# A change to a kernel

A Trainium2 kernel in raw Bass. Each change is traced through the code before it is run; then its result is given, and at the end why.

## The inputs

From the reference program:

~~~python
D_MODEL = 2048
BATCH = 1
SEQ = 256
DEPTH = 1
CHUNK = 64
Q_BLOCK = 128
N_BRANCH = 3
D_RNN = D_MODEL // 2
N_RNN_BLOCKS = 8
RNN_BLOCK = D_RNN // N_RNN_BLOCKS
CONV_WIDTH = 4
LRU_C = 8.0
N_HEADS = 8
HEAD_DIM = 128
D_ATTN = N_HEADS * HEAD_DIM
D_POOL = D_MODEL // 2
POOL_WINDOWS = (2, 4, 8, 16)
N_POOL_GROUPS = 4
POOL_GROUP = D_POOL // N_POOL_GROUPS
D_FF = ((-(-8 * D_MODEL // 3) + 255) // 256) * 256
NORM_EPS = 1e-6
IN_SIZES = (D_RNN, D_RNN, D_ATTN, D_ATTN, D_ATTN, N_HEADS, D_POOL, N_BRANCH * D_MODEL)
D_IN = D_RNN * 2 + D_ATTN * 3 + N_HEADS + D_POOL + N_BRANCH * D_MODEL
MIX_DIM = D_MODEL
RWKV_HEAD = 64
RWKV_DIM = MIX_DIM // 2
RWKV_HEADS = RWKV_DIM // RWKV_HEAD
RWKV_DECAY_LORA = max(32, int(round(1.8 * RWKV_DIM ** 0.5 / 32)) * 32)
RWKV_AAA_LORA = max(32, int(round(1.8 * RWKV_DIM ** 0.5 / 32)) * 32)
RWKV_MV_LORA = max(32, int(round(0.6 * RWKV_DIM ** 0.5 / 32)) * 32)
RWKV_GN_EPS = RWKV_HEAD * 1e-5
RWKV_L2_EPS = 1e-12
GDN_HEAD = 128
def setup_inputs(seed=0):
    out = dict(first_inputs(seed))
    for name, value in second_inputs(seed + 1).items():
        if name != "x":
            out[name + "_2"] = value
    return out
def setup_inputs(seed=0):
    import zlib
    import numpy as np
    out = dict(_drawn_inputs(seed))
    spreads = {}
    factors = {'b_rg': 37.67,
     'b_ig': 23.467,
     'rwkv_w_up_2': 8.0,
     'rwkv_a0_2': 3.591,
     'rwkv_k_k_2': 11.164,
     'rwkv_k_a_2': 2.701,
     'rwkv_r_k_2': 3.451,
     'rwkv_ln_w_2': 2.86,
     'rwkv_ln_b_2': 8.0,
     'gdn_norm_w_2': 3.067}
    for name, (base, spread) in spreads.items():
        noise = np.random.default_rng([zlib.crc32(name.encode()), seed]).standard_normal(out[name].shape)
        drawn = base * np.exp(spread * noise) if base else spread * noise
        out[name] = __import__('jax').numpy.asarray(drawn.astype(out[name].dtype))
    for name, factor in factors.items():
        out[name] = (out[name] * factor).astype(out[name].dtype)
    return out
~~~

## The kernel

This version passes the check below. Parts that the changes do not touch are left out, as marked.

~~~python
from contextlib import ExitStack
import concourse.bass as bass
from concourse import mybir
F32 = mybir.dt.float32
F32R = mybir.dt.float32r
ALU = mybir.AluOpType
ACT = mybir.ActivationFunctionType
AX_X = mybir.AxisListType.X
P = 128
T = 256
D = 2048
KT = D // P
NT = 8
H = 8
# ... lines 15 to 18 left out
KB = 1024
# ... lines 20 to 24 left out
        self.strips, self.bodies, self.sources = strips, bodies, sources
        ring, hi = self.ring, self.hi
        self.per = sum(n for n, _ in strips)
        self.base = before.base + before.per * before.bodies if before else 0
# ... lines 29 to 33 left out
        at = 0
# ... lines 35 to 47 left out
def build(nc, a, out):
    ctx = ExitStack()
    with ctx:
        base = -(-nc.sbuf_base // 64) * 64
        RING, XO, HHO, HLO, HO = base, base + 48 * KB, base + 64 * KB, base + 80 * KB, base + 96 * KB
        WO = base + 112 * KB
        CO = WO + 80 * KB
        used = {}
        def at(name, shape, off, dt=F32):
            return nc.alloc_sbuf_tensor_at(name, shape, dt, offset=off)
        const_at = [CO]
        def const(name, shape, dt=F32):
            n = 4
            for s in shape[1:]:
                n *= s
            t = at(name, shape, const_at[0], dt)
            const_at[0] += -(-n // 32) * 32
            assert const_at[0] <= nc.sbuf_usable_end, name
            return t
# ... lines 67 to 69 left out
        def bank(b):
            return psum[:, b, :]
# ... lines 72 to 82 left out
        U = {0: at("u_in", [P, KT, T], HO), 1: at("u_ffn", [P, KT, T], WO + 32 * KB)}
# ... lines 84 to 91 left out
        TO = WO + 48 * KB
# ... lines 93 to 101 left out
        gated_sum = at("gated_sum", [P, 2, CN], TO + 24 * KB)
        Fh = at("ffn_hi", [P, FT, T], HO, F32R)
        Fl = at("ffn_lo", [P, FT, T], HO + FT * KB, F32R)
# ... lines 105 to 113 stand in the diff
        ssq = const("sum_squares", [P, 2, 4])
        ssq2 = const("sum_squares_gained", [P, 2, 4])
        rcol, rcol1 = const("rstd_col", [P, 2]), const("rstd_col_final1", [P, 2])
        lam8 = const("lam8", [P, NT])
# ... lines 118 to 130 stand in the diff
        w_rg = at("w_rg_s", [P, NT, P], WO + 24 * KB)
# ... lines 132 to 138 stand in the diff
        groups = [[("g_mix", 16), ("conv_w", 32), ("conv_b", 8), ("b_rg", 8), ("b_ig", 8), ("lru_lambda", 8),
# ... lines 140 to 144 left out
        for g in groups:
            spans.append((ncols, sum(k for _, k in g)))
            for n, k in g:
                col[n] = ncols
# ... lines 149 to 157 stand in the diff
                                                     chunk_masks[:, 7, :], chunk_masks[:, 8, :])
# ... lines 159 to 164 stand in the diff
        CH = 64
# ... lines 166 to 182 left out
        kk, rw_tmp, bonus = slot("kk", HO), slot("rw_scratch", HO + 8 * KB), slot("bonus", HHO + 8 * KB)
# ... lines 184 to 196 left out
        y_rw = Vw
# ... lines 198 to 204 stand in the diff
        GU = (16, 64)
        x_gc, xt_gc = slot("gd_x_chunks", TO + 4 * KB, GU), slot("gd_xt_chunks", R2, GU)
# ... lines 207 to 212 left out
        o_g, o_sq = slot("gd_o", HO + 8 * KB), slot("gd_o_sq", TO)
# ... lines 214 to 219 left out
        def bc(m, n):
            return m[:].unsqueeze(1).to_broadcast([P, n, P])
# ... lines 222 to 235 stand in the diff
# ... lines 236 to 238 left out
        def step(name):
            e, k = step_of[name]
            made[e] += 1
            assert made[e] == k, name
            return step_sem[e]
        def at_step(name):
            e, k = step_of[name]
            return step_sem[e], k
        sems = {}
        def S(name):
            if name not in sems:
                sems[name] = sem(name)
            return sems[name]
# ... lines 252 to 254 left out
        par_landed = sem("params_landed")
# ... lines 256 to 263 left out
        ffn_silu, ffn_up, ffn_turned, rows_read, col_ready = (
# ... lines 265 to 267 left out
        mw_landed, mix_tables = sem("mixer_weights_landed"), sem("mixer_tables_built")
# ... lines 269 to 274 left out
        f_rows = sem("f_rows")
# ... lines 276 to 334 left out
            def settle(ins):
                n[0] += 1
                ins.then_inc(chain[name], 1)
                e.wait_ge(chain[name], n[0])
            return settle
        def loops(e, g, body, last=None):
# ... lines 341 to 349 left out
        def _(sp):
# ... lines 351 to 356 left out
            for g, tile in zip(groups, rows):
                r = 0
                for n, k in g:
# ... lines 360 to 365 left out
                    elif n == "rwkv_mu_2":
                        sp.dma_start(tile[r + 26:r + 27, 0:32], src[26 * P:3360].rearrange("(r c) -> r c", r=1)).then_inc(par_landed, 16)
                        sp.dma_start(tile[r:r + 26, :], src[0:26 * P].rearrange("(r c) -> r c", c=P)).then_inc(par_landed, 16)
# ... lines 369 to 372 left out
                    sp.dma_start(tile[r:r + k, :], src).then_inc(par_landed, 16)
# ... lines 374 to 380 stand in the diff
            def load(g, i, j0=0, j1=None):
                for j, src in list(enumerate(g.sources(i)))[j0:j1]:
                    wait(sp, chunks_used, g.chunk(i, j) - g.ring + 1)
                    sp.dma_start(raw[j % g.ring][:], src).then_inc(landed[j % g.ring], 16)
            def loads(g, last=None):
                loops(sp, g, lambda i: load(g, i), last)
            load(in1, 0, j0=4)
# ... lines 388 to 394 stand in the diff
# ... lines 395 to 398 left out
            sp.dma_start(gain_row[:], a["g_final"].unsqueeze(0).to_broadcast([P, D])).then_inc(gain_landed, 16)
# ... lines 400 to 439 left out
        def _(gp):
# ... lines 441 to 446 stand in the diff
                             pattern=[[-1, P]], channel_multiplier=1).then_inc(consts, 1)
            gp.affine_select(out=causal[:], in_=causal[:], compare_op=ALU.is_ge, fill=NEG, base=0,
                             pattern=[[-1, P]], channel_multiplier=1).then_inc(consts, 1)
# ... lines 450 to 452 left out
            for g, w in enumerate((2, 4, 8, 16)):
                for t in range(w - 1):
                    last = gp.memset(recip_cnt[:, g, t:t + 1], 1.0 / (t + 1))
            last.then_inc(mix_tables, 1)
# ... lines 457 to 473 stand in the diff
# ... lines 474 to 491 left out
            gp.wait_ge(chunks_used, dn1.end)
# ... lines 493 to 498 stand in the diff
            gp.wait_ge(S("rw_gram"), 20)
            gp.memset(state[:], 0.0).then_inc(S("rw_state"), 1)
            for half in range(2):
                hs = slice(4 * half, 4 * half + 4)
                for o, g, base, cm in ((0, x_g, -1, 1), (1, aqk, 0, -1)):
                    v = g[:].rearrange("p (c h) n -> p c h n", c=2)[:, :, hs, :]
                    gp.wait_ge(S("gd_gam"), 2 * half + o + 1)
                    gp.affine_select(out=v, in_=v, compare_op=ALU.is_ge, fill=0.0, base=base, pattern=[[0, 2], [0, 4], [-cm, P]],
                                     channel_multiplier=cm).then_inc(S("gd_gam_masked"), 1)
# ... lines 508 to 511 left out
        def _(pe):
# ... lines 513 to 520 left out
            tr(bank(0)[:, 0:KT], g_rows[:], ident[0:KT, 0:KT]).then_inc(g_turned, 1)
            def first_turn(q):
                pe.wait_ge(x_piece[q], 16)
                wait(pe, n_u, q - 1)
# ... lines 525 to 531 stand in the diff
# ... lines 532 to 677 left out
# ... lines 678 to 684 stand in the diff
# ... lines 685 to 730 left out
# ... lines 731 to 736 stand in the diff
                wait(pe, sc_exp, h - 1)
                s = bank(4 + h % 2)
                for t in range(2):
# ... lines 740 to 747 stand in the diff
# ... lines 748 to 808 left out
            def sums_of_heads(o, cols, src):
# ... lines 810 to 818 stand in the diff
                for n in range(n0, n1):
                    last = mm(bank(b0 + (n - n0) // 2)[:, (n % 2) * T:(n % 2 + 1) * T], m[:], src[:, n, :], start=(n % 2 == 0),
                              stop=True, skip_group_check=True)
                return last
            def token_scalars():
                pe.wait_ge(*at_step("g_out"))
                pe.wait_ge(*at_step("gd_cum"))
                pe.wait_ge(*at_step("gd_beta"))
                once = ident[0:2 * H, 0:2 * H].rearrange("p (h r) -> p h r", r=2)[:, :, 0]
                for c in range(2):
                    tk = slice(c * P, (c + 1) * P)
# ... lines 830 to 833 left out
            def in2_body(i):
                j = 0
                for s in range(2):
                    wait(pe, strips_out, in2.strip(i, s) - 1)
                    for c in range(4):
# ... lines 839 to 857 left out
                        if i == 3 and j == 0:
# ... lines 859 to 868 stand in the diff
                            head_sums(rw_tmp, 4, head_ones).then_inc(step("rk_sum"), 1)
# ... lines 870 to 881 stand in the diff
                tk = slice(cp * P, (cp + 1) * P)
# ... lines 883 to 939 left out
            for k in range(5):
# ... lines 941 to 947 left out
# ... lines 948 to 954 stand in the diff
                        tk = slice(c * P, (c + 1) * P)
# ... lines 956 to 1047 left out
            for k in range(5):
# ... lines 1049 to 1054 left out
                elif k == 2:
# ... lines 1056 to 1062 stand in the diff
                        tk = slice(c * P, (c + 1) * P)
# ... lines 1064 to 1071 left out
                    turn_v(0)
# ... lines 1073 to 1084 stand in the diff
                    for h in range(H):
                        last = mm(bank(2 + h // 4)[:, (h % 4) * P:(h % 4 + 1) * P], sel[:, h * P:(h + 1) * P], gb[:, P:T],
                                  start=(h % 4 == 0), stop=True, skip_group_check=True)
                    last.then_inc(step("gd_eg"), 1)
            for b in range(2):
                pe.wait_ge(S("gd_x_out"), 10 + b + 1)
# ... lines 1091 to 1127 left out
            def outputs():
                pe.wait_ge(S("gd_vn"), 1)
                for h in range(H):
# ... lines 1131 to 1134 left out
                    last = mm(b[:, o + P:o + T], v_new[:, h, :], aqk[:, 8 + h, :], start=False, stop=True, skip_group_check=True)
# ... lines 1136 to 1146 stand in the diff
# ... lines 1147 to 1149 left out
        def _(act):
# ... lines 1151 to 1388 left out
            act.wait_ge(*at_step("kk"))
            A(rw_tmp[:], kk[:], ACT.Square).then_inc(step("kk_sq"), 1)
# ... lines 1391 to 1395 left out
# ... lines 1396 to 1402 stand in the diff
            A(kk[:], cum[:], ACT.Exp).then_inc(step("e_plus"), 1)
# ... lines 1404 to 1410 left out
# ... lines 1411 to 1417 stand in the diff
# ... lines 1418 to 1420 left out
            for cp in range(2):
                for m, dst in enumerate((at_tok, bt_tok)):
                    act.wait_ge(S("rw_tok"), 4 * cp + m + 1)
                    A(dst[:, cp, :], psum[:, 2 * m:2 * m + 2, :].rearrange("p b n -> p (b n)"), ACT.Copy).then_inc(S("rw_ab_tok_out"), 1)
# ... lines 1425 to 1479 left out
            for m in range(4):
# ... lines 1481 to 1487 stand in the diff
# ... lines 1488 to 1491 left out
            act.wait_ge(S("gd_xt_made"), 1)
# ... lines 1493 to 1503 left out
            for b in range(4):
# ... lines 1505 to 1511 stand in the diff
# ... lines 1512 to 1526 left out
        def _(dve):
# ... lines 1528 to 1586 left out
            def softplus_series(tmp, w2, res):
                settle(V.tensor_scalar(res, w2, 1.0 / 17, None, ALU.mult))
                for m in range(15, 1, -2):
                    settle(V.scalar_tensor_tensor(res, res, 1.0 / m, w2, ALU.add, ALU.mult))
                settle(V.scalar_tensor_tensor(res, res, 1.0, tmp, ALU.add, ALU.mult))
# ... lines 1592 to 1597 left out
            def softplus_end(z, tmp, res):
                settle(V.tensor_scalar(tmp, z, 0.0, None, ALU.max))
                settle(V.scalar_tensor_tensor(res, res, 2.0, tmp, ALU.mult, ALU.add))
            def softplus(n, z, e, tmp, w2, res, meanwhile=None):
# ... lines 1602 to 1604 left out
# ... lines 1605 to 1610 stand in the diff
                    V.tensor_tensor(dst[:, bass.ds(i * 8 + s * 4, 4), :], pair(s % 2), rstds(), ALU.mult).then_inc(strips_out, 1)
# ... lines 1612 to 1634 left out
            def pool_level(w, src, dst, n0):
                V.tensor_tensor(dst[:, n0:, w:], src[:, n0:, w:], src[:, n0:, 0:T - w], ALU.add)
                settle(V.tensor_copy(dst[:, n0:, 0:w], src[:, n0:, 0:w]))
            pin = proj[:, 5 * NT:6 * NT, :]
# ... lines 1639 to 1652 stand in the diff
            chunks(in1, 0, 7, 8)
# ... lines 1654 to 1660 stand in the diff
# ... lines 1661 to 1730 left out
            V.tensor_tensor(t1b[:], t1b[:], ry, ALU.mult).then_inc(step("rnn_out"), 1)
# ... lines 1732 to 1740 stand in the diff
            V.tensor_tensor(yl[0][:], t1b[:], yh[0][:].bitcast(F32), ALU.subtract).then_inc(y_ready, 1)
# ... lines 1742 to 1752 stand in the diff
# ... lines 1753 to 1949 left out
            V.tensor_scalar(gn[0][:], row_sums[:], dtb[:], None, ALU.add).then_inc(step("ab_out"), 1)
            V.tensor_copy(lp[:, 0:2, :], bank(6).rearrange("p (k n) -> p k n", k=2))
            V.tensor_copy(lp[0:32, 2, :], bank(7)[0:32, 0:T]).then_inc(step("lora_out"), 1)
# ... lines 1953 to 1978 left out
            shifted(0).then_inc(step("r_shifted"), 1)
            chunks(in2, 2, 3, 4)
            dve.wait_ge(*at_step("gd_expA"))
            settle(V.tensor_scalar(gn[5][:], gn[4][:], alog[:], -1.0, ALU.mult, ALU.mult))
            for c in range(2):
                tk = slice(c * P, (c + 1) * P)
                last = V.tensor_tensor_scan(row_sums[:, tk], ones8[:, tk], gn[5][:, tk], 0.0, ALU.mult, ALU.add)
            settle(last)
            V.tensor_scalar(gn[7][:, 0:P], ones8[:, 0:P], row_sums[:, P - 1:P], None, ALU.mult)
            V.tensor_scalar(gn[5][:], row_sums[:], -1.0, None, ALU.mult).then_inc(step("gd_cum"), 1)
            dve.wait_ge(*at_step("ld_out"))
            settle(V.tensor_scalar(ld[:], ld[:], -0.6065306597126334, None, ALU.mult))
# ... lines 1991 to 1993 left out
            dve.wait_ge(*at_step("reset_built"))
# ... lines 1995 to 2001 left out
            V.tensor_tensor(ld[:], cum[:], ld[:], ALU.subtract).then_inc(step("l_prev"), 1)
# ... lines 2003 to 2008 left out
# ... lines 2009 to 2015 stand in the diff
            for n in range(NT):
                last = V.tensor_scalar(rw_tmp[:, n, :], a_lr[:, n, :], -1.0, pcol("rwkv_k_a_2", n), ALU.add, ALU.mult)
            settle(last)
# ... lines 2019 to 2025 stand in the diff
            for n in range(NT):
                last = V.scalar_tensor_tensor(rw_tmp[:, n, :], Rw[:, n, :], pcol("rwkv_r_k_2", n), Kw[:, n, :], ALU.mult, ALU.mult)
            last.then_inc(step("rk"), 1)
            chunks(in2, 3, 7, 8)
            dve.wait_ge(*at_step("kk_bc"))
            V.tensor_tensor(v4(kk[:]), psum[:, 4:8, :], v4(kk[:]), ALU.mult).then_inc(step("kk_out"), 1)
# ... lines 2032 to 2071 left out
            chunks(in2, 5, 5, 6)
# ... lines 2073 to 2082 stand in the diff
            dve.wait_ge(*at_step("gd_silu_v"))
            f(5, 0)
            f(5, 1)
            V.tensor_copy(Rt, kk[:]).then_inc(step("rw_fm"), 1)
            dve.wait_ge(*at_step("l2_bc"))
# ... lines 2088 to 2206 left out
# ... lines 2207 to 2217 stand in the diff
            normed(1)
# ... lines 2219 to 2221 left out
                last = V.tensor_tensor(q_g[:, h, :], cv[:, h // 2, P:T], bank(2 + h // 4)[:, (h % 4) * P:(h % 4 + 1) * P], ALU.mult)
# ... lines 2223 to 2229 stand in the diff
                V.tensor_copy(z_low[64:P, u, :].rearrange("p u n -> p (u n)"), bank(b)[64:P, :]).then_inc(S("gd_z_low_out"), 1)
# ... lines 2231 to 2248 left out
            V.tensor_tensor(v_new[:].rearrange("p k n -> p (k n)"), u_g[:, 8:16, :].rearrange("p k n -> p (k n)"),
                            psum[:, 2:4, :].rearrange("p b n -> p (b n)"), ALU.subtract).then_inc(S("gd_vn"), 1)
            chunks(wo2, 0, 1, 2)
            zz = proj2[:, 40:48, :]
            for b in range(4):
                dve.wait_ge(S("gd_o_sq"), b + 1)
                n = slice(2 * b, 2 * b + 2)
                last = V.scalar_tensor_tensor(o_g[:, n, :].rearrange("p k n -> p (k n)"), bank(b), pcol("gdn_norm_w_2"),
# ... lines 2257 to 2265 stand in the diff
                V.tensor_tensor(v4(yfin[:, 8 + 4 * q:12 + 4 * q, :]), v4(o_g[:, 4 * q:4 * q + 4, :]), psum[:, 6:8, :],
                                ALU.mult).then_inc(y2_made, 1)
            for q in range(2):
                dve.wait_ge(y2_hi, 2 + q)
                k = slice(8 + 4 * q, 12 + 4 * q)
                V.tensor_tensor(Ml[1][:, k, :], yfin[:, k, :], Mh[:, k, :].bitcast(F32), ALU.subtract).then_inc(y2_parts, 1)
# ... lines 2272 to 2314 left out
~~~

## The check

Each version is built for the chip and then run in the instruction-level simulator with its race detector on. The run must end, and the outputs must be finite and agree with the reference within bounds. A version can fail by a data race, a semaphore race, a deadlock, NaN or inf, wrong values, a read of memory that it has not written, or a refusal by the build. The simulator fills memory that was never written with NaN and refuses most reads of bytes that still belong to an earlier tile.

## Change 1, to the kernel above

~~~diff
--- before.py
+++ after.py
@@ -105,9 +105,11 @@
         act_gate = at("ffn_act", [P, 2, CN], HO + 2 * FT * KB)
         act_up = at("ffn_act_up", [P, 2, CN], HO + 2 * FT * KB + 4 * KB)
         ident = const("ident", [P, P])
+        pair_at = const_at[0]
         ones = const("ones", [P, P])
         causal_at = const_at[0]
-        causal = const("causal", [P, P])
+        causal, causal_r = const("causal", [P, P]), at("causal_r", [P, P], causal_at, F32R)
+        low_rows = const("low_rows", [64, 1])
         par1 = const("par1", [P, 316])
         rstd_at = const_at[0]
         rstd = const("rstd", [P, T])
@@ -118,13 +120,17 @@
         g_first = const("g_mix_col", [P, KT])
         g_rows = at("g_mix_rows", [KT, P], WO + 75 * KB)
         spt = [const(f"sp_tmp{n}", [P, NT]) for n in range(4)]
-        fT = [at(f"f_tmp{n}", [2 * H, T], TO + KB * n) for n in range(4)]
+        fT = [at(f"f_tmp{n}", [4 * H, T], TO + KB * n) for n in range(4)]
         ones_at = const_at[0]
         ones8 = const("ones_rows", [2 * H, T])
+        ones_twice = at("ones_rows_twice", [4 * H, T], ones_at)
+        row_sums_at = const_at[0]
         row_sums = const("row_sums", [2 * H, T])
-        bfor = const("b_forget_col", [2 * H, 1])
+        f_sums = at("forget_sums", [4 * H, T], row_sums_at)
+        bfor = const("b_forget_col", [4 * H, 1])
         wf_at = const_at[0]
         wf = const("w_forget", [P, KT, H])
+        ident_r = const("ident_r", [P, P], F32R)
         neg_max = const("neg_max", [P, 4])
         rowsum = const("rowsum", [P, 4])
         rows = [at(f"param_rows{n}", [P, P], WO + 76 * KB + 512 * n) for n in range(3)]
@@ -132,7 +138,7 @@
         w_ig = at("w_ig_s", [P, NT, P], WO + 28 * KB)
         w_pl = at("w_pool_s", [P, 4, 2, 256], WO + 32 * KB)
         recip_cnt = at("recip_cnt", [P, 4, T], WO + 16 * KB)
-        wf2 = at("w_forget_twice", [P, KT, 2 * H], TO)
+        wf2 = at("w_forget_rows", [P, KT, 4 * H], TO)
         probs = at("probs", [P, 2, 384], TO)
         probsT = at("probs_t", [P, 2, 384], TO + 3 * KB)
         vtok = at("v_tokens", [P, 2, 1024], HO + 8 * KB)
@@ -149,9 +155,11 @@
                 ncols += k
         def pcol(name, k=0, rows=P):
             return par1[0:rows, col[name] + k:col[name] + k + 1]
+        sel_at = const_at[0]
         sel = const("head_rows", [2 * H, 8 * P])
-        hsel, hsel_pair = at("head_cols", [P, NT, 2 * H], wf_at), at("head_cols_pair", [P, NT, 2 * H], causal_at)
-        head_rstd = at("head_rstd", [2 * H, T], rstd_at)
+        sel_copies, sel_r = at("head_rows_copies", [64, 8 * P], sel_at), at("head_rows_r", [64, 8 * P], sel_at, F32R)
+        hsel, hsel_pair = at("head_cols", [P, NT, 4 * H], wf_at), at("head_cols_pair", [P, NT, 4 * H], pair_at)
+        head_rstd, head_rstd_r = at("head_rstd", [64, T], rstd_at), at("head_rstd_r", [64, T], ones_at, F32R)
         chunk_masks = const("chunk_masks", [P, 10, 64])
         chunk_masks_upper = at("chunk_masks_upper", [P, 10, 64], WO + 24 * KB)
         low_c, low0_t_c, upper_strict, upper_incl = ([chunk_masks[:, n, :] for n in range(6)], chunk_masks[:, 6, :],
@@ -159,6 +167,7 @@
         chunk_eye = chunk_masks[:, 9, :]
         head_ones = const("head_ones64", [P, P])
         chunk_decay = const("chunk_decay", [P, NT, 4])
+        f_rows_r = at("forget_rows_r", [4 * H, T], const_at[0], F32R)
         gb = const("gdn_b", [2 * H, T])
         alog, dtb = const("gdn_A_log_col", [2 * H, 1]), const("gdn_dt_col", [2 * H, 1])
         tokp = const("gdn_token_scalars", [P, 12, H])
@@ -198,7 +207,9 @@
         gn_sq = slot("gn_squares", WO)
         cv = proj2[:, 24:40, :]
         gn = [at(f"gdn_small{n}", [2 * H, T], HO + 8 * KB + KB * n) for n in range(8)]
-        kk_rows, l2_rows = at("kk_rows", [2 * H, T], ones_at), at("l2_rows", [2 * H, T], ones_at)
+        kk_rows, l2_rows = at("kk_rows", [64, T], ones_at), at("l2_rows", [64, T], ones_at)
+        kk_rows_r, l2_rows_r = at("kk_rows_r", [64, T], row_sums_at, F32R), at("l2_rows_r", [64, T], row_sums_at, F32R)
+        UP = slice(32, 64)
         l2s = slot("gdn_l2", TO + 16 * KB, (8, T))
         x_g, aqk = slot("gd_x", HLO, (16, P)), slot("gd_aqk_t", TO + 8 * KB, (16, P))
         nt_g, xt_g = slot("gd_nt", HO + 8 * KB, (16, P)), slot("gd_xt", TO + 16 * KB, (16, P))
@@ -222,14 +233,14 @@
         def bcc(m, n):
             return m.unsqueeze(1).to_broadcast([P, n, 64])
         STEPS = {
-            "gpsimd": ["rows_cleared", "masks_built", "reset_built"],
+            "gpsimd": ["rows_cleared", "masks_built", "pair_built", "reset_built"],
             "tensor": ["lora_mm", "lora_turned", "zw_mm", "za_mm", "g_mm", "gd_tok", "kk_sum", "kk_bc", "rk_sum", "gd_l2", "l2_bc",
                 "gd_g_rows0", "gd_g_rows1", "gd_gram", "gd_nt0", "gd_nt1", "gd_nt2", "gd_nt3", "gn_mean0", "gn_mean1", "gd_v_t0", "gd_v_t1", "gd_v_t2",
                 "gd_v_t3", "gn_var", "gd_k_t0", "gd_k_t1", "gn_bc0", "gn_bc1", "gd_eg", "gd_qk_gram", "gd_z_low0", "gd_z_low1", "gd_x_low0", "gd_x_low1", "gd_u0",
                 "gd_u1", "gd_u2", "gd_u3", "gd_w", "gd_s", "gd_ws", "gd_o0", "gd_o1", "gd_o2", "gd_o3", "gd_o_sum", "gd_o_bc0", "gd_o_bc1"],
             "scalar": ["lora_tok", "lora_act", "gd_beta", "gd_expA", "ld_out", "a_out", "g_out", "gd_eg_rows", "kk_sq", "gd_tok_exp",
                 "e_prev", "kk_root", "e_plus", "e_minus", "gd_sig_qk", "gd_sq", "gd_l2_root", "gd_sig_v", "gate_kept", "at_kept"],
-            "vector": ["wf_spread", "f_raw", "rnn_out", "x_rescaled", "lora_lo", "ab_out", "lora_out", "lora_in", "kk", "r_shifted", "gd_cum",
+            "vector": ["wf_spread", "f_raw", "rnn_out", "rows_rounded", "x_rescaled", "lora_lo", "ab_out", "lora_out", "lora_in", "kk", "r_shifted", "gd_cum",
                 "gd_tok_out", "l_prev", "gd_scalars", "kk_mean", "kk_rows", "rk", "kk_out", "at_made", "rw_bonus", "gd_cv_qk", "rt_made",
                 "gd_silu_qk", "bt_made", "gd_cv_v", "gd_l2_mean", "l2_rows", "kw_made", "gd_silu_v", "rw_fm", "gd_qk"],
         }
@@ -374,7 +385,8 @@
                     r += k
             with nc.allow_non_contiguous_dma(reason="8 values"):
                 for r in range(2):
-                    sp.dma_start(bfor[r:2 * H:2, :], a["b_forget"].rearrange("a h -> h a")).then_inc(par_landed, 16)
+                    for r0 in (0, 2 * H):
+                        sp.dma_start(bfor[r0 + r:r0 + 2 * H:2, :], a["b_forget"].rearrange("a h -> h a")).then_inc(par_landed, 16)
                     sp.dma_start(alog[r:2 * H:2, :], a["gdn_A_log_2"].rearrange("a h -> h a")).then_inc(par_landed, 16)
                     sp.dma_start(dtb[r:2 * H:2, :], a["gdn_dt_bias_2"].rearrange("a h -> h a")).then_inc(par_landed, 16)
                 sp.dma_start(wf[:], w_in[:, :, 5120:5128]).then_inc(par_landed, 16)
@@ -388,7 +400,11 @@
             sp.dma_start(w_rg[:], a["w_rg"][0].rearrange("n c d -> c n d")).then_inc(mw_landed, 16)
             sp.dma_start(w_ig[:], a["w_ig"][0].rearrange("n c d -> c n d")).then_inc(mw_landed, 16)
             sp.dma_start(w_pl[:], a["w_pool"][0].rearrange("g (t p) d -> p g t d", p=P)).then_inc(mw_landed, 16)
-            for i in range(1, in1.bodies):
+            load(in1, 1)
+            sp.wait_ge(mix_tables, 2)
+            for r in range(2 * H, 64, 2 * H):
+                sp.dma_start(sel_copies[r:r + 2 * H, :], sel[:]).then_inc(S("head_rows_copied"), 16)
+            for i in range(2, in1.bodies):
                 load(in1, i)
             for i in range(mer.bodies):
                 load(mer, i)
@@ -441,6 +457,7 @@
             settle = settler(gp, "gpsimd")
             gp.memset(rows[1][:], 0.0).then_inc(step("rows_cleared"), 1)
             gp.memset(ident[:], 0.0)
+            gp.memset(low_rows[:], 0.0)
             gp.memset(causal[:], 0.0)
             settle(gp.memset(ones[:], 1.0))
             gp.affine_select(out=ident[:], in_=ident[:], compare_op=ALU.not_equal, fill=1.0, base=0,
@@ -457,17 +474,22 @@
             def keep(m, base, pattern, cm):
                 settle(gp.affine_select(out=m[:], in_=m[:], compare_op=ALU.is_ge, fill=0.0, base=base,
                                         pattern=pattern, channel_multiplier=cm))
+            settle(gp.affine_select(out=low_rows[:], in_=low_rows[:], compare_op=ALU.is_ge, fill=-1.0, base=47, pattern=[[0, 1]],
+                                    channel_multiplier=-1))
+            gp.affine_select(out=low_rows[0:32, :], in_=low_rows[0:32, :], compare_op=ALU.is_ge, fill=-1.0, base=15, pattern=[[0, 1]],
+                             channel_multiplier=-1)
             settle(gp.memset(sel[:], 1.0))
             keep(sel, 0, [[1, 8 * P]], -64)
             gp.affine_select(out=sel[:], in_=sel[:], compare_op=ALU.is_ge, fill=0.0, base=63, pattern=[[-1, 8 * P]],
                              channel_multiplier=64).then_inc(mix_tables, 1)
             gp.wait_ge(ffn_split, FF // CN)
-            for m in (head_ones, hsel, hsel_pair):
+            for m in (head_ones, hsel):
                 settle(gp.memset(m[:], 1.0))
-            keep(hsel, 0, [[P, NT], [-64, 2 * H]], 1)
-            keep(hsel, 63, [[-P, NT], [64, 2 * H]], -1)
-            keep(hsel_pair, 0, [[-2, NT], [1, 2 * H]], 0)
-            keep(hsel_pair, 1, [[2, NT], [-1, 2 * H]], 0)
+            twice = lambda m: m[:].rearrange("p n (m r) -> p n m r", m=2)
+            settle(gp.affine_select(out=twice(hsel), in_=twice(hsel), compare_op=ALU.is_ge, fill=0.0, base=0,
+                                    pattern=[[P, NT], [0, 2], [-64, 2 * H]], channel_multiplier=1))
+            settle(gp.affine_select(out=twice(hsel), in_=twice(hsel), compare_op=ALU.is_ge, fill=0.0, base=63,
+                                    pattern=[[-P, NT], [0, 2], [64, 2 * H]], channel_multiplier=-1))
             keep(head_ones, 0, [[-CH, P // CH], [0, CH]], 1)
             keep(head_ones, CH - 1, [[CH, P // CH], [0, CH]], -1)
             def chunk_mask(m, first):
@@ -493,6 +515,12 @@
             settle(gp.memset(chunk_masks_upper[:], 1.0))
             chunk_mask(chunk_masks_upper, CH)
             gp.tensor_tensor(chunk_masks[:], chunk_masks[:], chunk_masks_upper[:], ALU.add).then_inc(step("masks_built"), 1)
+            gp.wait_ge(rows_read, 2)
+            settle(gp.memset(hsel_pair[:], 1.0))
+            settle(gp.affine_select(out=twice(hsel_pair), in_=twice(hsel_pair), compare_op=ALU.is_ge, fill=0.0, base=0,
+                                    pattern=[[-2, NT], [0, 2], [1, 2 * H]], channel_multiplier=0))
+            gp.affine_select(out=twice(hsel_pair), in_=twice(hsel_pair), compare_op=ALU.is_ge, fill=0.0, base=1,
+                             pattern=[[2, NT], [0, 2], [-1, 2 * H]], channel_multiplier=0).then_inc(step("pair_built"), 1)
             gp.wait_ge(*at_step("r_shifted"))
             settle(gp.memset(reset, 1.0))
             gp.memset(reset.rearrange("p k (c t) -> p (k c) t", t=CH)[:, :, 0:1], 0.0).then_inc(step("reset_built"), 1)
@@ -525,7 +553,7 @@
                 turn_x(q, 2 + q % 2, X)
             def turn_params():
                 pe.wait_ge(n_u, 4)
-                pe.wait_ge(par_landed, 16 * (sum(len(g) for g in groups) + 8))
+                pe.wait_ge(par_landed, 16 * (sum(len(g) for g in groups) + 10))
                 for (c, k), tile in zip(spans, rows):
                     last = tr(bank(6)[:, c:c + k], tile[0:k, :], ident[0:k, 0:k])
                 last.then_inc(par_turned, 1)
@@ -678,7 +706,7 @@
             def forget_logits():
                 pe.wait_ge(*at_step("wf_spread"))
                 for k in range(KT):
-                    last = mm(bank(5)[0:2 * H, 0:T], wf2[:, k, :], U[0][:, k, :], start=(k == 0), stop=(k == KT - 1))
+                    last = mm(bank(5)[0:4 * H, 0:T], wf2[:, k, :], U[0][:, k, :], start=(k == 0), stop=(k == KT - 1))
                 last.then_inc(f_logits, 1)
             def pool_products():
                 pe.wait_ge(*at_step("f_raw"))
@@ -731,6 +759,7 @@
             q, kk = proj[:, 2 * NT:3 * NT, :], proj[:, 3 * NT:4 * NT, :]
             def scores(h):
                 if h == 0:
+                    pe.wait_ge(*at_step("rows_rounded"))
                     pe.wait_ge(f_rows, 1)
                     pe.wait_ge(mix_tables, 2)
                     pe.wait_ge(i_sig, NT)
@@ -740,8 +769,8 @@
                     n, o = (t + 1) * P, t * P
                     dst = s[:, t * P:t * P + n]
                     mm(dst, q[:, h, o:o + P], kk[:, h, 0:n], start=(t == 0), stop=False, skip_group_check=True)
-                    mm(dst, sel[:, h * P:(h + 1) * P], row_sums[:, 0:n], start=False, stop=False, skip_group_check=True)
-                    last = mm(s[:, t * P + o:t * P + n], ident[:], causal[:], start=False, stop=True, skip_group_check=True)
+                    mm(dst, sel_r[0:4 * H, h * P:(h + 1) * P], f_rows_r[:, 0:n], start=False, stop=False, skip_group_check=True)
+                    last = mm(s[:, t * P + o:t * P + n], ident_r[:], causal_r[:], start=False, stop=True, skip_group_check=True)
                 last.then_inc(sc_mm, 1)
             def turn(h):
                 pe.wait_ge(sc_p, h + 1)
@@ -810,9 +839,9 @@
                 for n in range(NT):
                     last = mm(o, cols[:, n, :], src[:, n, :], start=(n == 0), stop=(n == NT - 1), skip_group_check=True)
                 return last
-            def over_heads(b0, rows, n0=0, n1=NT):
+            def over_heads(b0, rows, n0=0, n1=NT, heads=sel_r[UP, :]):
                 for n in range(n0, n1):
-                    last = mm(bank(b0 + (n - n0) // 2)[:, (n % 2) * T:(n % 2 + 1) * T], sel[:, n * P:(n + 1) * P], rows[:],
+                    last = mm(bank(b0 + (n - n0) // 2)[:, (n % 2) * T:(n % 2 + 1) * T], heads[:, n * P:(n + 1) * P], rows,
                               start=(n % 2 == 0), stop=True, skip_group_check=True)
                 return last
             def head_sums(src, b0, m, n0=0, n1=NT):
@@ -859,10 +888,10 @@
                             pe.wait_ge(*at_step("masks_built"))
                             pe.wait_ge(*at_step("gd_tok_out"))
                             pe.wait_ge(*at_step("kk_sq"))
-                            sums_of_heads(bank(6)[0:2 * H, 0:T], hsel, rw_tmp).then_inc(step("kk_sum"), 1)
+                            sums_of_heads(bank(6)[UP, 0:T], hsel, rw_tmp).then_inc(step("kk_sum"), 1)
                         if i == 3 and j == 5:
                             pe.wait_ge(*at_step("kk_rows"))
-                            over_heads(4, kk_rows).then_inc(step("kk_bc"), 1)
+                            over_heads(4, kk_rows_r[UP, :]).then_inc(step("kk_bc"), 1)
                         if i == 4 and j == 0:
                             pe.wait_ge(*at_step("rk"))
                             pe.wait_ge(*at_step("kk_out"))
@@ -870,12 +899,13 @@
                         if i == 5 and j == 4:
                             pe.wait_ge(*at_step("rw_bonus"))
                             pe.wait_ge(*at_step("gd_sq"))
-                            sums_of_heads(bank(4)[0:2 * H, 0:T], hsel_pair, l2s).then_inc(step("gd_l2"), 1)
+                            pe.wait_ge(*at_step("pair_built"))
+                            sums_of_heads(bank(4)[UP, 0:T], hsel_pair, l2s).then_inc(step("gd_l2"), 1)
                         j += 1
             for i in range(in2.bodies):
                 in2_body(i)
             pe.wait_ge(*at_step("l2_rows"))
-            over_heads(4, l2_rows).then_inc(step("l2_bc"), 1)
+            over_heads(4, l2_rows_r[UP, :]).then_inc(step("l2_bc"), 1)
             pe.wait_ge(strips_out, in2.sbase + in2.ns * in2.bodies)
             pe.wait_ge(*at_step("kw_made"))
             for cp in range(2):
@@ -948,7 +978,7 @@
                 inverse_x(k, 3)
                 if k < 2:
                     pe.wait_ge(S("gd_fall"), 2 * k)
-                    over_heads(2, row_sums, 4 * k, 4 * k + 4).then_inc(step(f"gd_g_rows{k}"), 1)
+                    over_heads(2, row_sums[:], 4 * k, 4 * k + 4, sel[:]).then_inc(step(f"gd_g_rows{k}"), 1)
                 elif k == 2:
                     pe.wait_ge(S("gd_fall"), 4)
                     for c in range(2):
@@ -1056,7 +1086,7 @@
                     turn_k(1)
                 elif k == 3:
                     pe.wait_ge(S("gn_m"), 1)
-                    over_heads(2, head_rstd, 4, 8).then_inc(step("gn_bc1"), 1)
+                    over_heads(2, head_rstd_r[UP, :], 4, 8).then_inc(step("gn_bc1"), 1)
                 else:
                     pe.wait_ge(S("gd_qg"), 1)
                     for c in range(2):
@@ -1073,12 +1103,12 @@
                 elif k == 1:
                     pe.wait_ge(S("gn_sq"), 2)
                     pe.wait_ge(S("gd_v_beta"), 4)
-                    sums_of_heads(bank(2)[0:2 * H, 0:T], hsel, gn_sq).then_inc(step("gn_var"), 1)
+                    sums_of_heads(bank(2)[UP, 0:T], hsel, gn_sq).then_inc(step("gn_var"), 1)
                     turn_k(0)
                 elif k == 2:
                     pe.wait_ge(S("gd_k_out"), 2)
                     pe.wait_ge(S("gn_rows"), 1)
-                    over_heads(2, head_rstd, 0, 4).then_inc(step("gn_bc0"), 1)
+                    over_heads(2, head_rstd_r[UP, :], 0, 4).then_inc(step("gn_bc0"), 1)
                 elif k == 3:
                     pe.wait_ge(S("gn_m"), 2)
                     pe.wait_ge(*at_step("gd_eg_rows"))
@@ -1136,11 +1166,11 @@
                     if h % 2:
                         last.then_inc(step(f"gd_o{h // 2}"), 1)
                 pe.wait_ge(S("gd_o_sq"), 4)
-                sums_of_heads(bank(6)[0:2 * H, 0:T], hsel_pair, o_sq).then_inc(step("gd_o_sum"), 1)
+                sums_of_heads(bank(6)[UP, 0:T], hsel_pair, o_sq).then_inc(step("gd_o_sum"), 1)
                 pe.wait_ge(S("gd_o_rows"), 1)
-                over_heads(6, head_rstd, 0, 4).then_inc(step("gd_o_bc0"), 1)
+                over_heads(6, head_rstd_r[UP, :], 0, 4).then_inc(step("gd_o_bc0"), 1)
                 pe.wait_ge(y2_made, 1)
-                over_heads(6, head_rstd, 4, 8).then_inc(step("gd_o_bc1"), 1)
+                over_heads(6, head_rstd_r[UP, :], 4, 8).then_inc(step("gd_o_bc1"), 1)
             values()
             last_turn = out_product(wo2, y2_parts, 0, 3, (None, state_product, outputs))
             ups(up2, 1, 3, last_turn)
@@ -1396,7 +1426,7 @@
             A(ld[:], ld[:], ACT.Exp).then_inc(step("e_prev"), 1)
             chunks(in2, 3, 1, 4)
             act.wait_ge(*at_step("kk_mean"))
-            A(kk_rows[:], kk_rows[:], ACT.Sqrt).then_inc(step("kk_root"), 1)
+            A(kk_rows[UP, :], kk_rows[UP, :], ACT.Sqrt).then_inc(step("kk_root"), 1)
             chunks(in2, 3, 4, 8)
             chunks(in2, 4, 0, 4)
             act.wait_ge(*at_step("at_made"))
@@ -1411,7 +1441,7 @@
             A(l2s[:], cv[:, 0:8, :], ACT.Square).then_inc(step("gd_sq"), 1)
             chunks(in2, 5, 4, 7)
             act.wait_ge(*at_step("gd_l2_mean"))
-            A(l2_rows[:], l2_rows[:], ACT.Sqrt).then_inc(step("gd_l2_root"), 1)
+            A(l2_rows[UP, :], l2_rows[UP, :], ACT.Sqrt).then_inc(step("gd_l2_root"), 1)
             chunks(in2, 5, 7, 8)
             act.wait_ge(*at_step("gd_cv_v"))
             A(cv[:, 8:16, :], spare, ACT.Sigmoid).then_inc(step("gd_sig_v"), 1)
@@ -1481,7 +1511,7 @@
                 scaled_v(m)
             scaled_k(0)
             act.wait_ge(S("gn_mean_sq"), 1)
-            A(head_rstd[:], head_rstd[:], ACT.Sqrt).then_inc(S("gn_root"), 1)
+            A(head_rstd[UP, :], head_rstd[UP, :], ACT.Sqrt).then_inc(S("gn_root"), 1)
             scaled_k(1)
             chunk_hi(0)
             chunk_hi(1)
@@ -1505,7 +1535,7 @@
                 act.wait_ge(*at_step(f"gd_o{b}"))
                 A(o_sq[:, 2 * b:2 * b + 2, :].rearrange("p k n -> p (k n)"), bank(b), ACT.Square).then_inc(S("gd_o_sq"), 1)
             act.wait_ge(S("gd_o_mean"), 1)
-            A(head_rstd[:], head_rstd[:], ACT.Sqrt).then_inc(S("gd_o_root"), 1)
+            A(head_rstd[UP, :], head_rstd[UP, :], ACT.Sqrt).then_inc(S("gd_o_root"), 1)
             for q in range(2):
                 act.wait_ge(y2_made, q + 1)
                 A(Mh[:, 8 + 4 * q:12 + 4 * q, :], yfin[:, 8 + 4 * q:12 + 4 * q, :], ACT.Copy).then_inc(y2_hi, 1)
@@ -1605,6 +1635,12 @@
                 softplus_argument(n, e, tmp, w2)
                 softplus_series(tmp, w2, res)
                 softplus_end(z, tmp, res)
+            def split_rows(rows, r, p):
+                settle(V.tensor_copy(r[p, :], rows[p, :]))
+                return V.scalar_tensor_tensor(r[p, :], r[p, :].bitcast(F32), low_rows[p, :], rows[p, :], ALU.mult, ALU.add)
+            def inverse_rows(rows, r):
+                settle(V.reciprocal(rows[UP, :], rows[UP, :]))
+                return split_rows(rows, r, UP)
             def to_proj(g, dst):
                 def f(i, s):
                     strip_done(dve, g, i, s)
@@ -1639,14 +1675,16 @@
             flat = lambda t: t.rearrange("p k n -> p (k n)")
             chunks(in1, 0, 4, 5)
             to_slot(0, 0)
-            dve.wait_ge(par_landed, 16 * (sum(len(g) for g in groups) + 8))
-            V.tensor_copy(wf2[:].rearrange("p k (m r) -> p (k m) r", r=2),
-                          wf[:].rearrange("p k m -> p (k m)").unsqueeze(2).to_broadcast([P, KT * H, 2])).then_inc(step("wf_spread"), 1)
+            dve.wait_ge(par_landed, 16 * (sum(len(g) for g in groups) + 10))
+            for m in range(2):
+                last = V.tensor_copy(wf2[:, :, 2 * H * m:2 * H * (m + 1)].rearrange("p k (h r) -> p k h r", r=2),
+                                     wf[:].unsqueeze(3).to_broadcast([P, KT, H, 2]))
+            last.then_inc(step("wf_spread"), 1)
             chunks(in1, 0, 5, 6)
             c0 = col["lru_lambda"]
             settle(V.tensor_scalar(spt[0][:], par1[:, c0:c0 + NT], -1.0, None, ALU.mult))
             V.scalar_tensor_tensor(spt[1][:], spt[0][:], -1.0, spt[0][:], ALU.mult, ALU.max).then_inc(sp_abs, 1)
-            V.memset(ones8[:], 1.0)
+            V.memset(ones_twice[:], 1.0)
             chunks(in1, 0, 6, 7)
             softplus_argument(0, spt[1][:], spt[2][:], spt[3][:])
             softplus_series(spt[2][:], spt[3][:], lam8[:])
@@ -1654,7 +1692,7 @@
             softplus_end(spt[0][:], spt[2][:], lam8[:])
             V.tensor_scalar(lam8[:], lam8[:], -8.0, None, ALU.mult).then_inc(lam_ready, 1)
             dve.wait_ge(f_logits, 1)
-            V.tensor_tensor(row_sums[:], bank(5)[0:2 * H, 0:T], rstd[0:2 * H, :], ALU.mult).then_inc(step("f_raw"), 1)
+            V.tensor_tensor(f_sums[:], bank(5)[0:4 * H, 0:T], rstd[0:4 * H, :], ALU.mult).then_inc(step("f_raw"), 1)
             chunks(in1, 1, 0, 1)
             to_slot(0, 1)
             chunks(in1, 1, 1, 2)
@@ -1732,9 +1770,13 @@
             chunks(in1, 4, 7, 8)
             chunks(in1, 5, 0, 1)
             to_slot(4, 1)
+            dve.wait_ge(S("head_rows_copied"), 48)
+            V.tensor_copy(ident_r[:], ident[:])
+            V.tensor_copy(causal_r[:], causal[:])
+            V.tensor_copy(sel_r[:], sel_copies[:]).then_inc(step("rows_rounded"), 1)
             chunks(in1, 5, 1, 2)
             dve.wait_ge(*at_step("f_raw"))
-            settle(V.tensor_scalar(fT[0][:], row_sums[:], bfor[:], -1.0, ALU.add, ALU.mult))
+            settle(V.tensor_scalar(fT[0][:], f_sums[:], bfor[:], -1.0, ALU.add, ALU.mult))
             V.scalar_tensor_tensor(fT[1][:], fT[0][:], -1.0, fT[0][:], ALU.mult, ALU.max).then_inc(sp_abs, 1)
             chunks(in1, 5, 2, 3)
             dve.wait_ge(y_hi, 2)
@@ -1742,11 +1784,12 @@
             chunks(in1, 5, 3, 4)
             softplus_argument(1, fT[1][:], fT[2][:], fT[3][:])
             chunks(in1, 5, 4, 5)
-            softplus_series(fT[2][:], fT[3][:], row_sums[:])
+            softplus_series(fT[2][:], fT[3][:], f_sums[:])
             chunks(in1, 5, 5, 6)
-            softplus_end(fT[0][:], fT[2][:], row_sums[:])
-            settle(V.tensor_tensor_scan(fT[0][:], ones8[:], row_sums[:], 0.0, ALU.mult, ALU.subtract))
-            V.tensor_scalar(row_sums[:], fT[0][:], -1.0, None, ALU.mult).then_inc(f_rows, 1)
+            softplus_end(fT[0][:], fT[2][:], f_sums[:])
+            settle(V.tensor_tensor_scan(fT[0][:], ones_twice[:], f_sums[:], 0.0, ALU.mult, ALU.subtract))
+            settle(V.tensor_scalar(f_sums[:], fT[0][:], -1.0, None, ALU.mult))
+            split_rows(f_sums, f_rows_r, slice(0, 4 * H)).then_inc(f_rows, 1)
             chunks(in1, 5, 6, 8)
             def row_max(h):
                 dve.wait_ge(sc_mm, h + 1)
@@ -2009,7 +2052,7 @@
             shift_difference(2)
             chunks(in2, 3, 2, 3)
             dve.wait_ge(*at_step("kk_sum"))
-            V.tensor_scalar(kk_rows[:], bank(6)[0:2 * H, 0:T], 1e-12, None, ALU.add).then_inc(step("kk_mean"), 1)
+            V.tensor_scalar(kk_rows[UP, :], bank(6)[UP, 0:T], 1e-12, None, ALU.add).then_inc(step("kk_mean"), 1)
             settle(shifted(2))
             chunks(in2, 3, 3, 4)
             dve.wait_ge(*at_step("a_out"))
@@ -2019,7 +2062,7 @@
             chunks(in2, 3, 4, 5)
             f(3, 0)
             dve.wait_ge(*at_step("kk_root"))
-            V.reciprocal(kk_rows[:], kk_rows[:]).then_inc(step("kk_rows"), 1)
+            inverse_rows(kk_rows, kk_rows_r).then_inc(step("kk_rows"), 1)
             chunks(in2, 3, 5, 6)
             settle(V.scalar_tensor_tensor(Kw, rw_tmp[:], 1.0, Kw, ALU.add, ALU.mult))
             chunks(in2, 3, 6, 7)
@@ -2073,10 +2116,10 @@
             conv(1, 3).then_inc(step("gd_cv_v"), 1)
             chunks(in2, 5, 6, 7)
             dve.wait_ge(*at_step("gd_l2"))
-            V.tensor_scalar(l2_rows[:], bank(4)[0:2 * H, 0:T], 1e-6, None, ALU.add).then_inc(step("gd_l2_mean"), 1)
+            V.tensor_scalar(l2_rows[UP, :], bank(4)[UP, 0:T], 1e-6, None, ALU.add).then_inc(step("gd_l2_mean"), 1)
             chunks(in2, 5, 7, 8)
             dve.wait_ge(*at_step("gd_l2_root"))
-            V.reciprocal(l2_rows[:], l2_rows[:]).then_inc(step("l2_rows"), 1)
+            inverse_rows(l2_rows, l2_rows_r).then_inc(step("l2_rows"), 1)
             V.tensor_tensor(Kw, Kw, cum[:], ALU.mult).then_inc(step("kw_made"), 1)
             dve.wait_ge(*at_step("gd_sig_v"))
             V.tensor_tensor(cv[:, 8:16, :], cv[:, 8:16, :], spare, ALU.mult).then_inc(step("gd_silu_v"), 1)
@@ -2207,11 +2250,11 @@
             chunk_z(1)
             chunk_x(1)
             dve.wait_ge(*at_step("gn_var"))
-            V.tensor_scalar(head_rstd[:], bank(2)[0:2 * H, 0:T], 1.0 / 64, 64e-5, ALU.mult, ALU.add).then_inc(S("gn_mean_sq"), 1)
+            V.tensor_scalar(head_rstd[UP, :], bank(2)[UP, 0:T], 1.0 / 64, 64e-5, ALU.mult, ALU.add).then_inc(S("gn_mean_sq"), 1)
             chunk_z(2)
             chunk_x(2)
             dve.wait_ge(S("gn_root"), 1)
-            V.reciprocal(head_rstd[:], head_rstd[:]).then_inc(S("gn_rows"), 1)
+            inverse_rows(head_rstd, head_rstd_r).then_inc(S("gn_rows"), 1)
             normed(0)
             chunk_z(3)
             chunk_x(3)
@@ -2223,7 +2266,7 @@
             last.then_inc(S("gd_qg"), 1)
             chunk_x(4)
             dve.wait_ge(S("gd_x_out"), 12)
-            V.memset(head_rstd[:, 0:1], 0.0).then_inc(S("gd_xt_made"), 1)
+            V.memset(head_rstd[UP, 0:1], 0.0).then_inc(S("gd_xt_made"), 1)
             for b in range(2):
                 u = slice(8 * b, 8 * b + 8)
                 dve.wait_ge(*at_step(f"gd_z_low{b}"))
@@ -2257,9 +2300,9 @@
                                               zz[:, n, :].rearrange("p k n -> p (k n)"), ALU.mult, ALU.mult)
             last.then_inc(S("gd_oz"), 1)
             dve.wait_ge(*at_step("gd_o_sum"))
-            V.tensor_scalar(head_rstd[:], bank(6)[0:2 * H, 0:T], 1.0 / P, 1e-6, ALU.mult, ALU.add).then_inc(S("gd_o_mean"), 1)
+            V.tensor_scalar(head_rstd[UP, :], bank(6)[UP, 0:T], 1.0 / P, 1e-6, ALU.mult, ALU.add).then_inc(S("gd_o_mean"), 1)
             dve.wait_ge(S("gd_o_root"), 1)
-            V.reciprocal(head_rstd[:], head_rstd[:]).then_inc(S("gd_o_rows"), 1)
+            inverse_rows(head_rstd, head_rstd_r).then_inc(S("gd_o_rows"), 1)
             dve.wait_ge(S("gd_oz"), 1)
             for q in range(2):
                 dve.wait_ge(*at_step(f"gd_o_bc{q}"))
~~~

### Trace

1. The hunks in order.
- Tiles: `pair_at` marks the offset of `ones`. `causal_r` aliases `causal`. New consts are `low_rows` [64,1] and `ident_r`. `fT`, `bfor`, `wf2`, `hsel` and `hsel_pair` grow from 16 rows or columns to 32.
- Aliases: `sel_copies`/`sel_r` (64 rows over `sel`), `head_rstd_r` (at `ones_at`), `kk_rows_r`/`l2_rows_r` (at `row_sums_at`), `f_rows_r` (at `gb`), `UP` = 32..63.
- STEPS: `pair_built` and `rows_rounded` are added.
- SP: two more `bfor` DMAs, then three DMAs copying `sel` after `load(in1, 1)`.
- GpSimd: builds `low_rows`; doubles `hsel`; moves `hsel_pair` behind `rows_read`.
- PE: 32-column forget logits; f32r terms in `scores`; per-head sums written to partitions 32..63; `over_heads` by default in f32r.
- ACT: four Sqrt sites move to `UP`.
- DVE: `split_rows`, `inverse_rows`, the spread, the rounding block, and the forget chain on 32 rows.

2. Does space run out? Growth is 32 (`low_rows`) + 512 (`ident_r`) = 544 bytes; `bfor` still takes 32. The visible consts are:
- `ident`, `ones`, `causal` 1536; `low_rows` 32; `par1` 1280; `rstd` 1024;
- `ssq`, `ssq2`, `rcol`, `rcol1`, `lam8` 160; `g_first` 64; `spt` 128;
- `ones8` and `row_sums` 2048; `bfor` 32; `wf` 512; `ident_r` 512; `neg_max` and `rowsum` 64;
- `sel` 4096; `chunk_masks` 2560; `head_ones` 512; `chunk_decay` 128; `gb` 1024; `alog` and `dtb` 64; `tokp` 384.

The sum is 16160. `CO` is base + 192 KiB, and the Trainium skill's SBUF page gives about 208 KiB usable, so about 16384 bytes remain if base is 0. That leaves at most 224 bytes. `nc.sbuf_base` and any consts in left-out lines are not visible, so a refusal stays possible but is not shown.

3. Do the enlarged aliases overwrite live data?
- `hsel` is 8*32*4 = 1024 bytes at `wf_at`, covering `wf` (512) and the adjacent `ident_r` (512). `ident_r` is read in `scores`, in the first mixer. `hsel` is set after `gp.wait_ge(ffn_split, FF // CN)`, in the FFN that follows. No conflict.
- `hsel_pair` is 1024 bytes at `pair_at`, covering `ones` and `causal`. `causal_r` is finished after the first attention. `ones` is guarded by `gp.wait_ge(rows_read, 2)`. The lines that read `ones` and increment `rows_read` are left out, so neither a late read nor an unreachable wait can be shown here.
- `wf2` is 2 KiB at TO, over `fT[0]` and `fT[1]`. Both are written after `f_raw`, which waits `f_logits`, the last read of `wf2`. Any other tenant of TO + 1 KiB during strip 0 is not printed.

4. Is the row split right? The first select on `low_rows` keeps 47 − p >= 0, so p = 48..63 gets −1. The second, on rows 0..31, keeps 15 − p >= 0, so p = 16..31 gets −1. `split_rows` rounds, settles, then computes r*low + rows. At low = 0 the F32R output is the rounded row (high part); at low = −1 it is rows − high (low part). The `sel` copies land at 16, 32 and 48, so each half meets the same head pattern. High plus low multiplied by exact ones restores the value. All three operands start in the same quadrant, so the VectorE page's two-quadrant hazard does not arise.

5. Are the duplicated values right? For `hsel`, p + 128n − 64r >= 0 and 63 − 128n + 64r − p >= 0 hold for both m. For n = 0, p = 70, r = 1: 6 and 57, kept. For n = 7, p = 127, r = 15: 63 and 0, kept. For `hsel_pair`, r − 2n >= 0 and 1 + 2n − r >= 0 give r = 2n, 2n+1. `wf2` column 16m + 2h + r holds head h, and `bfor[r0 + r:r0 + 16:2]` fills eight rows in each of four DMAs. Rows 16..31 therefore equal rows 0..15 before the split.

6. Do the counts close? Before, the `bfor`/`alog`/`dtb` loop issued 3*2 = 6 DMAs; now it issues 4*2 = 8, so +8 becomes +10 in both printed waits. Copies: range(16, 64, 16) gives 16, 32, 48, so 3*16 = 48, matching `dve.wait_ge(S("head_rows_copied"), 48)`. That is the full total, as the DMA page requires. In STEPS order, `rnn_out`, `rows_rounded`, `x_rescaled` and `masks_built`, `pair_built`, `reset_built` match the printed code order.

7. Can SP's `sp.wait_ge(mix_tables, 2)` hang? GpSimd's second increment follows the `sel` build, before `gp.wait_ge(ffn_split, ...)`. The printed GpSimd lines up to there wait on nothing that a later load supplies. DVE needs the copies only after `to_slot(4, 1)`; SP issues them after `load(in1, 1)`. No cycle appears.

8. Is `sel` rounded safely in place? The DMAs read rows 0..15 and write the others; DVE starts after all 48. PE waits `rows_rounded` at h = 0 of `scores`. The values are 0 and 1, so later F32 reads through `sel[:]` see the same bytes. `ident` and `causal` were written by GpSimd before the `mix_tables` increment that gates the copies. `low_rows` precedes the settled `memset` of `sel`, on the same path. Closed.

9. Do the new row homes collide? `kk_rows_r` and `l2_rows_r` occupy partitions 32..63 at `row_sums_at`; the cumulative `row_sums` read by `gd_g_rows` is on 0..15. `l2_rows_r` replaces `kk_rows_r` after DVE has waited `kk_bc`. The second write of `head_rstd_r` follows `normed(1)`, whose body is not printed. Independently of it, PE issued `gn_bc1` long before `gd_o_sum`, which DVE waits on, and the TensorE page says MATMULs complete in program order. `f_rows_r` lies over `gb`, a second-layer tile. No race is visible.

10. Are the PE operands legal? Sums: K = 128, M = 32, output at partition 32, a legal column tile. `over_heads` with its default `heads`: both operands at 32..63, K = 32, both F32R and both written as F32R by DVE; N = 256. `scores`: `sel_r[0:32]` with `f_rows_r` of 32 rows. The PSUM page warns against different row tiles in one bank at once. `gn_bc0` (row tile 32) and `gd_eg` (row tile 0) share banks 2 and 3, but `pe.wait_ge(S("gn_m"), 2)` separates them. `kk_sum`, `gd_l2`, `gn_var` and `gd_o_sum` are read by DVE at the same `UP` rows. The four ACT Sqrts on these rows moved to `UP` too.

11. Weighing: every printed count, alias and value closes. The riskiest new access is `hsel_pair` over `ones`; the printed closing line is `gp.wait_ge(rows_read, 2)`, with PE held by `at_step("pair_built")`. Its readers are left out. Remaining doubts, in order: build space with at most 224 bytes to spare, then a late reader of `ones`. The forecast is a pass.

Verdict before the run: it passes the check (chance of passing: 74 in 100).

### Result

The version read memory that it had not written, or went out of bounds.

~~~text
RuntimeError: Attempt to read data for sbuf tensor head_rows_copies_137 (id: 94) accessed memory that's potentially conflicting with
  - head_rows_136 (line 57, 
~~~

## Trying a fix

Step 8 takes aliased bytes as readable through any tensor over them. The message names the tensor being read, `head_rows_copies_137` (id 94), and the owner of the bytes, `head_rows_136`; it is cut inside its second line. GpSimd writes rows 0..15 through `sel`; three copies fill rows 16..63 through `sel_copies`. `V.tensor_copy(sel_r[:], sel_copies[:])` then reads all 64, so 16 rows still belong to `head_rows`. The change's alias set this off. One 64-row tensor must therefore be built, copied and rounded from; GpSimd's selects leave zeros in rows 16..63 until the copies land. The same slip stands later: `gd_g_rows` and `gd_eg` read `sel` after `sel_r` has taken its bytes, and the second-layer scan reads `ones8` although only `ones_twice` was set. The first two need a float32 view of `sel_r`, the last a fresh write.

~~~diff
--- before.py
+++ after.py
@@ -157,6 +157,6 @@
             return par1[0:rows, col[name] + k:col[name] + k + 1]
         sel_at = const_at[0]
-        sel = const("head_rows", [2 * H, 8 * P])
-        sel_copies, sel_r = at("head_rows_copies", [64, 8 * P], sel_at), at("head_rows_r", [64, 8 * P], sel_at, F32R)
+        sel = const("head_rows", [64, 8 * P])
+        sel_r = at("head_rows_r", [64, 8 * P], sel_at, F32R)
         hsel, hsel_pair = at("head_cols", [P, NT, 4 * H], wf_at), at("head_cols_pair", [P, NT, 4 * H], pair_at)
         head_rstd, head_rstd_r = at("head_rstd", [64, T], rstd_at), at("head_rstd_r", [64, T], ones_at, F32R)
@@ -404,5 +404,5 @@
             sp.wait_ge(mix_tables, 2)
             for r in range(2 * H, 64, 2 * H):
-                sp.dma_start(sel_copies[r:r + 2 * H, :], sel[:]).then_inc(S("head_rows_copied"), 16)
+                sp.dma_start(sel[r:r + 2 * H, :], sel[0:2 * H, :]).then_inc(S("head_rows_copied"), 16)
             for i in range(2, in1.bodies):
                 load(in1, i)
@@ -979,5 +979,5 @@
                 if k < 2:
                     pe.wait_ge(S("gd_fall"), 2 * k)
-                    over_heads(2, row_sums[:], 4 * k, 4 * k + 4, sel[:]).then_inc(step(f"gd_g_rows{k}"), 1)
+                    over_heads(2, row_sums[:], 4 * k, 4 * k + 4, sel_r[0:2 * H, :].bitcast(F32)).then_inc(step(f"gd_g_rows{k}"), 1)
                 elif k == 2:
                     pe.wait_ge(S("gd_fall"), 4)
@@ -1114,5 +1114,5 @@
                     pe.wait_ge(*at_step("gd_eg_rows"))
                     for h in range(H):
-                        last = mm(bank(2 + h // 4)[:, (h % 4) * P:(h % 4 + 1) * P], sel[:, h * P:(h + 1) * P], gb[:, P:T],
+                        last = mm(bank(2 + h // 4)[:, (h % 4) * P:(h % 4 + 1) * P], sel_r[0:2 * H, h * P:(h + 1) * P].bitcast(F32), gb[:, P:T],
                                   start=(h % 4 == 0), stop=True, skip_group_check=True)
                     last.then_inc(step("gd_eg"), 1)
@@ -1774,5 +1774,5 @@
             V.tensor_copy(ident_r[:], ident[:])
             V.tensor_copy(causal_r[:], causal[:])
-            V.tensor_copy(sel_r[:], sel_copies[:]).then_inc(step("rows_rounded"), 1)
+            V.tensor_copy(sel_r[:], sel[:]).then_inc(step("rows_rounded"), 1)
             chunks(in1, 5, 1, 2)
             dve.wait_ge(*at_step("f_raw"))
@@ -2024,4 +2024,5 @@
             dve.wait_ge(*at_step("gd_expA"))
             settle(V.tensor_scalar(gn[5][:], gn[4][:], alog[:], -1.0, ALU.mult, ALU.mult))
+            settle(V.memset(ones8[:], 1.0))
             for c in range(2):
                 tk = slice(c * P, (c + 1) * P)
~~~

Every printed read now goes through the tensor that last wrote its bytes. Space is unchanged, since a const costs the same per partition for 16 or 64 rows, and `head_rows_copied` still reaches 48. The new `memset` is settled ahead of the scan and `kk_rows` is written later. Left-out readers of `sel`, `ones8` or `ones`, and row-wise sharing of `row_sums_at`, remain the risks; a pass is more likely than not. Chance of passing: 72 in 100.

The patched version passed the check.

The run confirms that the patched version passes; it was not run on a chip. The patch only quiets the check: copies, waits and values stay as they were, and `ones8` is set to the 1.0 it already held. It gives up no part of the change; it adds one settled `memset` on VectorE, and GpSimd's build of `sel` now covers 64 rows, of which rows 16..63 are zero until the copies land. The cause says the scan needs "a fresh write", but reading `ones_twice[0:2 * H, ...]` is another possible mend. No run tested that hunk or the two float32 views alone.

## Why change 1 failed

The rule comes from the stated check and the message: most reads of bytes through one tensor while they still belong to another are refused, even at the same address. In the first kernel `sel` had one name for writer and readers, and so had `ones8`.

By the code a chip would get the right bytes: `sp.wait_ge(mix_tables, 2)` orders the copies, and the full 48 means that all three have landed, which the DMA page says.

The trace in hindsight. Step 8 is the false step. Its sentence "The DMAs read rows 0..15 and write the others; DVE starts after all 48." is true, but it proves order and address only. Listing the writers of `sel_copies` by name gives rows 16, 32 and 48 onward, against a read of `sel_copies[:]` from row 0.

The same step's "later F32 reads through `sel[:]` see the same bytes" repeats the slip. Those reads likely would have been refused as well (not run).

Step 2 counted `ones8` for space and step 1's alias list left out `ones_twice`, but no step asked who writes and reads those bytes. Change 1 moved the printed memset to `ones_twice`, while `V.tensor_tensor_scan(row_sums[:, tk], ones8[:, tk], ...)` still read the old name. That too is likely a refusal, not run. Step 11's "every printed count, alias and value closes" rests on step 8 and is false for the aliases.

Step 2's total of 16160 and step 6's counts recount correctly, but space was not the risk.

To carry over. When a change lays a second tensor over the same offset, list for every read which name last wrote its bytes, row by row. Correct order and correct bytes do not by themselves satisfy this checker if part of the range was written under the other name.
